# A change to a kernel

A Trainium2 kernel in Tile for eight cores. Each change is traced through the code before it is run; then its result is given, and at the end why.

## The inputs

From the reference program:

~~~python
D_MODEL = 1024
BATCH = 1
SEQ = 1024
DEPTH = 2
N_MIXERS = 4
GROUP_W = D_MODEL // N_MIXERS
CONV_K = 31
S5_CH = 16
S5_GROUPS = GROUP_W // S5_CH
S5_STATE = 64
SHORT_K = 3
DA_HEADS = 4
DA_VDIM = GROUP_W // DA_HEADS
DA_QKDIM = DA_VDIM // 2
ROT_DIM = DA_QKDIM // 4
ROPE_THETA = 500000.0
Q_BLOCK = 128
FFN_HIDDEN = -(-8 * D_MODEL // (3 * 256)) * 256
IN_CONF = 2 * GROUP_W
IN_S5 = GROUP_W
IN_SC = 3 * GROUP_W
IN_DA = 3 * GROUP_W
OFF_S5 = IN_CONF
OFF_SC = OFF_S5 + IN_S5
OFF_DA = OFF_SC + IN_SC
IN_TOTAL = OFF_DA + IN_DA
DEEPNORM_ALPHA = (2.0 * DEPTH) ** 0.25
DEEPNORM_BETA = (8.0 * DEPTH) ** -0.25
LN_EPS = 1e-5
kernel_name = "hybrid_parallel_mixer_encoder"
~~~

The reference program's inputs, by name, type and shape, before any split over the cores:

~~~text
x: bfloat16 [1, 1024, 1024]
w_in: bfloat16 [2, 1024, 2304]
w_out: bfloat16 [2, 1024, 1024]
conf_dw_w: bfloat16 [2, 31, 256]
conf_dw_b: bfloat16 [2, 256]
conf_ln_g: bfloat16 [2, 256]
conf_ln_b: bfloat16 [2, 256]
s5_a_re: bfloat16 [2, 2, 16, 64]
s5_a_im: bfloat16 [2, 2, 16, 64]
s5_log_step: bfloat16 [2, 2, 16]
s5_b_re: bfloat16 [2, 2, 16, 64, 16]
s5_b_im: bfloat16 [2, 2, 16, 64, 16]
s5_c_re: bfloat16 [2, 2, 16, 16, 64]
s5_c_im: bfloat16 [2, 2, 16, 16, 64]
s5_d: bfloat16 [2, 256]
s5_w_glu: bfloat16 [2, 256, 256]
s5_b_glu: bfloat16 [2, 256]
sc_conv_w: bfloat16 [2, 3, 256]
da_lq1: bfloat16 [2, 32]
da_lk1: bfloat16 [2, 32]
da_lq2: bfloat16 [2, 32]
da_lk2: bfloat16 [2, 32]
da_subln_g: bfloat16 [2, 64]
ln1_g: bfloat16 [2, 1024]
ln1_b: bfloat16 [2, 1024]
w_ffn1: bfloat16 [2, 1024, 2816]
w_ffn3: bfloat16 [2, 1024, 2816]
w_ffn2: bfloat16 [2, 2816, 1024]
ln2_g: bfloat16 [2, 1024]
ln2_b: bfloat16 [2, 1024]
~~~

## The kernel

This version passes the check below. Parts that the changes do not touch are left out, as marked.

~~~python
import math
from contextlib import nullcontext
import ml_dtypes
import numpy as np
import concourse.bass as bass
from concourse import mybir
from concourse.replica_groups import get_cc_xor_peer_info
A = mybir.AluOpType
F = mybir.ActivationFunctionType
X = mybir.AxisListType.X
BF = mybir.dt.bfloat16
F32 = mybir.dt.float32
DEPTH = 2
ALPHA = (2.0 * DEPTH) ** 0.25
EPS = 1e-5
GROUPS = [list(range(8))]
FCH = [(0, 512), (512, 512), (1024, 512), (1536, 512), (2048, 512), (2560, 256)]
C_ID, C_AL, C_PM, C_ON, C_EB, C_J31, C_J3, C_MK, C_END = 0, 128, 256, 384, 512, 752, 799, 830, 846
def input_shard_spec():
    return {}
def _const_table():
    t = np.zeros((128, C_END), np.float32)
# ... lines 23 to 66 left out
def _body(tc, nc, ins, outs, pid, cst_d, rope_d, sb, sb2, ring, psb, pso, psa):
    class Pin:
        def __init__(self, eng):
            self.eng, self.on = eng, False
        def __getattr__(self, nm):
            f = getattr(self.eng, nm)
            def call(*a, **k):
                r = f(*a, **k)
                return tc.keep_in_program_order(r) if self.on and nm != "dma_start" else r
            return call
    V, S, G = Pin(nc.vector), Pin(nc.scalar), nc.gpsimd
    class PE:
        pin = False
        def matmul(self, *a, **k):
            r = nc.tensor.matmul(*a, **k)
            return tc.keep_in_program_order(r) if self.pin else r
        def transpose(self, *a, **k):
            r = nc.tensor.transpose(*a, **k)
            return tc.keep_in_program_order(r) if self.pin else r
    T = PE()
    def bank(shape, dt=F32):
        return psb.tile(shape, dt, name="bank", tag="bank")
    def bank_a(shape, dt=F32):
        return psa.tile(shape, dt, name="acc", tag="acc")
    def bank2(shape, dt=F32):
        return psb.tile(shape, dt, name="st", tag="st")
    wq = []
    def wdma(out, in_):
        d = nc.sync.dma_start(out=out, in_=in_)
        if len(wq) >= 2:
            tc.add_manual_dep(
                d.ins, wq[-2].ins.name,
                mybir.DependencyInfo(mybir.DependencyClass.Sync, mybir.DependencyReason.DATA),
                reason="pace",
            )
        wq.append(d)
    cst = sb.tile([128, C_END], BF, name="cst")
    S.dma_start(out=cst[:], in_=cst_d[:, :])
    xr = sb.tile([128, 1024], BF, name="xr", tag="xh")
# ... lines 106 to 109 left out
    ident = cst[:, C_ID:C_ID + 128]
# ... lines 111 to 114 left out
    def ebig(j):
        return cst[0:16, C_EB + (7 - j) * 16:C_EB + (7 - j) * 16 + 128]
    def load_wi(l):
        wi = sb.tile([128, 8, 2304], BF, name="wi", tag="wi")
        src = ins["w_in"][l].rearrange("(k p) e -> p k e", p=128)
        for c0, c1 in ((1792, 2048), (1536, 1792), (2048, 2304), (0, 256), (256, 512), (512, 768),
                       (768, 1024), (1024, 1280), (1280, 1536)):
            wdma(wi[:, :, c0:c1], src[:, :, c0:c1])
        return wi
    def load_wo(l):
        wg = sb.tile([128, 2, 256], BF, name="wg", tag="wg")
        wdma(wg[:], ins["s5_w_glu"][l].rearrange("(t p) e -> p t e", p=128))
        wo = sb.tile([128, 6, 1024], BF, name="wo", tag="wo")
        src = ins["w_out"][l, 0:768].rearrange("(t p) e -> p t e", p=128)
        for t in (0, 2, 4):
            wdma(wo[:, t:t + 2, :], src[:, t:t + 2, :])
        wod = sb.tile([64, 4, 1024], BF, name="wod", tag="wod")
        wdma(wod[:], ins["w_out"][l, 768:1024].rearrange("(h e) d -> e h d", h=4))
        return wg, wo, wod
    def load_chunk(l, f):
        o, w = FCH[f]
        w1 = ring.tile([128, 8, 512], BF, name="w1", tag="w1")
        w3 = ring.tile([128, 8, 512], BF, name="w3", tag="w3")
        w2 = ring.tile([128, 4, 1024], BF, name="w2", tag="w2")
# ... lines 139 to 149 left out
    rope = sb.tile([128, 256], F32, name="rope")
    S.dma_start(out=rope[:], in_=rope_d[bass.ds(pid, 1)].rearrange("o p c -> (o p) c"))
    an = sb.tile([8, 3, 128], BF, name="an")
    for i, nm in enumerate(("s5_a_re", "s5_a_im")):
        S.dma_start(out=an[:, i, 0:64], in_=ins[nm].rearrange("l d (t g) n -> g (l d t) n", t=2)[bass.ds(pid, 1)].rearrange("o a n -> (o a) n"))
    ls = sb.tile([8, 1], BF, name="ls")
    S.dma_start(out=ls[:], in_=ins["s5_log_step"].rearrange("l d (t g) -> g (l d t)", t=2)[bass.ds(pid, 1)].rearrange("o (a u) -> (o a) u", u=1))
    cn = sb.tile([16, 2, 8, 64], BF, name="cn", tag="r2")
    bn = sb.tile([64, 2, 8, 16], BF, name="bn")
    for i, nm in enumerate(("re", "im")):
        S.dma_start(out=bn[:, i], in_=ins["s5_b_" + nm].rearrange("l d (t g) n p -> g n (l d t) p", t=2)[bass.ds(pid, 1)].rearrange("o n a p -> (o n) a p"))
        S.dma_start(out=cn[:, i],
                    in_=ins["s5_c_" + nm].rearrange("l d (t g) p n -> g p (l d t) n", t=2)[bass.ds(pid, 1)].rearrange("o p a n -> (o p) a n"))
    cw = sb.tile([31, 2, 2, 16], BF, name="cw")
    sw = sb.tile([3, 2, 2, 16], BF, name="sw")
    for l in range(DEPTH):
        G.dma_start(out=cw[:, l], in_=ins["conf_dw_w"][l].rearrange("k (t g p) -> g k t p", t=2, g=8)[bass.ds(pid, 1)].rearrange("o k t p -> (o k) t p"))
        G.dma_start(out=sw[:, l], in_=ins["sc_conv_w"][l].rearrange("k (t g p) -> g k t p", t=2, g=8)[bass.ds(pid, 1)].rearrange("o k t p -> (o k) t p"))
    lq = sb.tile([1, 4, 64], BF, name="lq")
    for i, nm in enumerate(("da_lq1", "da_lq2", "da_lk1", "da_lk2")):
        G.dma_start(out=lq[:, i, :], in_=ins[nm].rearrange("l (o d) -> o (l d)", o=1))
    sd = sb.tile([16, 4], BF, name="sd")
    prow = sb.tile([128, 128], BF, name="prow")
    V.memset(prow[:], 0.0)
    onesf = sb.tile([128, 128], F32, name="onesf")
    V.memset(onesf[:], 1.0)
    ones1 = onesf[0:1, :]
    magic = sb.tile([128, 1], F32, name="magic")
    V.memset(magic[:], 12582912.0)
    nmagic = sb.tile([128, 1], F32, name="nmagic")
    V.memset(nmagic[:], -12582912.0)
    mhalf = sb.tile([128, 4], F32, name="mhalf")
    V.memset(mhalf[:], -0.5)
    vsrc = sb.tile([128, 8, 65], BF, name="vsrc")
    V.memset(vsrc[:], 1.0)
    qkd = sb.tile([128, 8, 192], BF, name="qkd")
    V.memset(qkd[64:128, :, :], 0.0)
    V.memset(qkd[64:65, :, 0:128], 1.0)
    Q = [sb.tile([128, 8, 64], BF, name=f"Q{c}") for c in range(2)]
    V.memset(Q[0][:], 0.0)
    V.memset(Q[1][:], 0.0)
    mt = sb.tile([128, 8, 65], BF, name="mt")
    V.memset(mt[:], 0.0)
    yc = sb.tile([128, 4, 128], BF, name="yc")
    ys = sb.tile([128, 4, 128], BF, name="ys")
    V.memset(yc[:], 0.0)
    V.memset(ys[:], 0.0)
    cio = sb.tile([128, 128], F32, name="cio")
    V.tensor_tensor_scan(cio[:], onesf[:], onesf[:], -1.0, op0=A.mult, op1=A.add)
    def load_small():
        nc.sync.dma_start(out=sd[:], in_=ins["s5_d"].rearrange("l (t g p) -> g p (l t)", t=2, g=8)[bass.ds(pid, 1)].rearrange("o p a -> (o p) a"))
        for i, nm in enumerate(("ln1_g", "ln1_b", "ln2_g", "ln2_b")):
            nc.sync.dma_start(out=prow[16 * i:16 * i + 16, :], in_=ins[nm].rearrange("l (k p) -> (l k) p", p=128))
        for i, nm in enumerate(("conf_dw_b", "conf_ln_g", "conf_ln_b", "s5_b_glu")):
            nc.sync.dma_start(out=prow[64 + 4 * i:68 + 4 * i, :], in_=ins[nm].rearrange("l (k p) -> (l k) p", p=128))
        nc.sync.dma_start(out=prow[80:82, 0:64], in_=ins["da_subln_g"][:, :])
    def transpose8(src, gcol=None, bcol=None):
        pt = bank([128, 8, 128], BF)
        for k in range(8):
            T.transpose(pt[:, k, :], src[:, k * 128:(k + 1) * 128], ident)
        dst = sb2.tile([128, 8, 128], BF, name="xT", tag="xT")
        if gcol is None:
            for h in range(0, 8, 4):
                V.tensor_copy(dst[:, h:h + 4, :], pt[:, h:h + 4, :])
# ... lines 214 to 220 left out
        return dst
    T.pin = V.on = S.on = True
    xT = transpose8(xr)
    def prep_rows(pbank):
        ptp = pbank([128, 128], BF)
        T.transpose(ptp[:], prow[:], ident)
        prt = sb.tile([128, 128], F32, name="prt")
        V.tensor_copy(prt[:], ptp[:])
        hbg = sb.tile([128, 4], F32, name="hbg")
        V.tensor_scalar(hbg[:], prt[:, 76:80], 0.5, None, op0=A.mult)
        subg = sb.tile([64, 2], F32, name="subg")
        for l in range(DEPTH):
            li = 0.8 - 0.6 * math.exp(-0.3 * l)
            V.tensor_scalar(subg[:, l:l + 1], prt[0:64, 80 + l:81 + l], 1.0 - li, None, op0=A.mult)
        return prt, hbg, subg
    def pt_(nm, shape, dt=F32):
        return sb.tile(shape, dt, name=nm, tag=nm)
    def tt(E, o, a, b, op):
        E.tensor_tensor(o, a, b, op=op)
    scratch = {}
    def new_scratch(E, *parts):
        scratch[E] = parts
    def cmul(orr, oi, ar, ai, br, bi, shape, E=None):
        E = E or V
        sz = int(np.prod(shape[1:]))
        def tv(i):
            v = scratch[E][i][:, 0:sz]
            if len(shape) == 3:
                return v.rearrange("p (a b) -> p a b", a=shape[1])
            if len(shape) == 4:
                return v.rearrange("p (a b c) -> p a b c", a=shape[1], b=shape[2])
            return v
        tt(E, tv(0), ar, br, A.mult)
        tt(E, tv(1), ai, bi, A.mult)
        tt(E, orr, tv(0), tv(1), A.subtract)
        tt(E, tv(2), ar, bi, A.mult)
        tt(E, tv(3), ai, br, A.mult)
        tt(E, oi, tv(2), tv(3), A.add)
    MAGIC = 12582912.0
    def reduce_(out, k, x):
        V.tensor_scalar(k, x, 1.0 / (2 * math.pi), MAGIC, op0=A.mult, op1=A.add)
        V.tensor_scalar(k, k, MAGIC, None, op0=A.subtract)
        V.scalar_tensor_tensor(out, k, -6.28125, x, op0=A.mult, op1=A.add)
        V.scalar_tensor_tensor(out, k, -0.0019353071795864769, out, op0=A.mult, op1=A.add)
    class Prep:
        W = 8
        def __init__(self, pf):
            self.pf = pf
            self.ap = pt_("ap", [128, 3, 8])
            self.sc = pt_("sc", [128, 18, 8])
            self.r8 = pt_("r8", [128, 8])
        def mul(self, o, a, b):
            tt(V, o, a, b, A.mult)
        def first(self):
            mul, ap, r8 = self.mul, self.ap, self.r8
            V.tensor_copy(an[:, 0:2, 64:128], an[:, 0:2, 0:64])
            V.tensor_copy(an[:, 2, :], ls[:].broadcast_to([8, 128]))
            pa = self.pf[:, 0:24].rearrange("p (i w) -> p i w", i=3)
            for i in range(3):
                T.matmul(pa[:, i, :], lhsT=an[:, i, :], rhs=ident[0:8, 0:8], start=True, stop=True)
            V.tensor_copy(ap[:], pa)
        def second(self):
            mul, ap, r8 = self.mul, self.ap, self.r8
            step, mag, th, kk, rr = (self.sc[:, i, :] for i in range(5))
            t0 = self.sc[:, 9, :]
            S.activation(step, ap[:, 2, :], F.Exp)
            yield
            mul(t0, ap[:, 0, :], step)
            S.activation(mag, t0, F.Exp)
            mul(th, ap[:, 1, :], step)
            lp = pt_("lp", [1, 2, 64])
            V.tensor_tensor(lp[:], lq[:, 0:2, :], lq[:, 2:4, :], op=A.mult)
            le = pt_("le", [1, 2, 2, 2])
            V.tensor_reduce(le[:, 0], lp[:].rearrange("o i (l d) -> o i l d", l=2), axis=X, op=A.add)
            self.lexp = S.activation(le[:, 1], le[:, 0], F.Exp)
            self.le = le
            reduce_(rr, kk, th)
            V.tensor_scalar(t0, rr, 8.0, None, op0=A.mult)
            reduce_(r8[:], kk, t0)
            V.tensor_scalar(rr, rr, 3.1415925, -3.1415925, op0=A.min, op1=A.max)
        def sines(self):
            rr, sn, sh = (self.sc[:, i, :] for i in range(4, 7))
            S.activation(sn, rr, F.Sin)
            S.activation(sh, rr, F.Sin, scale=0.5)
        def trig(self, l, pool, tag):
            d, r8 = P[l], self.r8
            ct, st = pt_("ct", [128, 4, 128]), pt_("st", [128, 4, 128])
            an_ = pool.tile([128, 4, 128], F32, name=tag, tag=tag)
            d["ct"], d["st"] = ct, st
            for a in range(4):
                if a == 2:
                    yield
                S.activation(st[:, a, :], cio[:], F.Copy, scale=r8[:, 4 * l + a:4 * l + a + 1])
            yield
            V.tensor_scalar(ct[:], st[:], 1.0 / (2 * math.pi), MAGIC, op0=A.mult, op1=A.add)
            V.tensor_scalar(ct[:], ct[:], MAGIC, None, op0=A.subtract)
            V.scalar_tensor_tensor(an_[:], ct[:], -6.28125, st[:], op0=A.mult, op1=A.add)
            V.scalar_tensor_tensor(an_[:], ct[:], -0.0019353071795864769, an_[:], op0=A.mult, op1=A.add)
            V.tensor_scalar(an_[:], an_[:], 3.1415925, -3.1415925, op0=A.min, op1=A.max)
            yield
            S.activation(st[:], an_[:], F.Sin)
            d["sin"] = S.activation(ct[:], an_[:], F.Sin, scale=0.5)
        def cosine(self, l):
            ct = P[l]["ct"]
            S.activation(ct[:], ct[:], F.Square)
            S.activation(ct[:], ct[:], F.Identity, bias=onesf[:, 0:1], scale=-2.0)
        def c_stack(self, pb):
            pcn = pb[0:64, 0:256].rearrange("p (i c) -> p i c", i=2)
            for i in range(2):
                for a in range(8):
                    T.transpose(pcn[:, i, a * 16:a * 16 + 16], cn[:, i, a, :], ident[0:16, 0:16])
            cc = pt_("cc", [128, 2, 8, 16])
            ccf = cc[:].rearrange("p i a q -> p i (a q)")
            S.copy(ccf[0:64], pcn)
            S.mul(ccf[64:128, 0], pcn[:, 1], -1.0)
            S.copy(ccf[64:128, 1], pcn[:, 0])
            self.cc = cc
        def b_stack(self):
            bs = pt_("bs", [128, 2, 8, 16])
            S.copy(bs[0:64], bn[:])
            S.copy(bs[64:128, 0], bn[:, 1])
            S.mul(bs[64:128, 1], bn[:, 0], -1.0)
            self.bs = bs
        def lam(self):
            le = self.le
            lam0 = pt_("lam0", [1, 2])
            for l in range(DEPTH):
                li = 0.8 - 0.6 * math.exp(-0.3 * l)
                V.scalar_tensor_tensor(lam0[:, l:l + 1], le[:, 1, 1, l:l + 1], -li, le[:, 1, 0, l:l + 1], op0=A.add, op1=A.subtract)
            pl = self.pf[:, 24:26]
            T.matmul(pl, lhsT=ones1, rhs=lam0[:], start=True, stop=True)
            nlam = pt_("nlam", [128, 2])
            V.tensor_copy(nlam[:], pl)
            for l in range(DEPTH):
                P[l]["nlam"] = nlam[:, l:l + 1]
        def abar(self):
            mul, ap = self.mul, self.ap
            step, mag, th, kk, rr, sn, sh, cm1, cs = (self.sc[:, i, :] for i in range(9))
            t0, t1, t2, t3, pr, den, fr, fi, mm1 = (self.sc[:, i, :] for i in range(9, 18))
            lr, lim = ap[:, 0, :], ap[:, 1, :]
            mul(t0, lr, lr)
            mul(t1, lim, lim)
            tt(V, den, t0, t1, A.add)
            V.reciprocal(den, den)
            rho8 = pt_("rho8", [128, 8])
            mul(t0, mag, mag)
            mul(t1, t0, t0)
            mul(rho8[:], t1, t1)
            V.tensor_scalar(mm1, mag, -1.0, None, op0=A.add)
            yield
            V.scalar_tensor_tensor(cm1, sh, -2.0, sh, op0=A.mult, op1=A.mult)
            V.tensor_scalar(cs, cm1, 1.0, None, op0=A.add)
            PA = pt_("PA", [128, 2, 9, 8])
            Ar, Ai = PA[:, 0], PA[:, 1]
            V.memset(Ar[:, 0, :], 1.0)
            V.memset(Ai[:, 0, :], 0.0)
            mul(Ar[:, 1, :], mag, cs)
            self.Ar, self.Ai, self.rho8, self.fr, self.fi = Ar, Ai, rho8, fr, fi
            mul(Ai[:, 1, :], mag, sn)
            mul(pr, mag, cm1)
            tt(V, pr, pr, mm1, A.add)
            mul(t0, pr, lr)
            mul(t1, Ai[:, 1, :], lim)
            tt(V, t0, t0, t1, A.add)
            mul(fr, t0, den)
            yield
            mul(t2, Ai[:, 1, :], lr)
            mul(t3, pr, lim)
            tt(V, t2, t2, t3, A.subtract)
            mul(fi, t2, den)
        def powers(self):
            Ar, Ai = self.Ar, self.Ai
            cmul(Ar[:, 2, :], Ai[:, 2, :], Ar[:, 1, :], Ai[:, 1, :], Ar[:, 1, :], Ai[:, 1, :], [128, 8])
            for (o, s_, m, w) in ((3, 1, 2, 2), (5, 1, 4, 4)):
                shp = [128, w, 8]
                cmul(Ar[:, o:o + w, :], Ai[:, o:o + w, :], Ar[:, s_:s_ + w, :], Ai[:, s_:s_ + w, :],
                     Ar[:, m, :].unsqueeze(1).broadcast_to(shp), Ai[:, m, :].unsqueeze(1).broadcast_to(shp), shp)
        def b_bar(self):
            bs = self.bs
            bb = pt_("bb", [128, 2, 8, 16])
            shp = [128, 8, 16]
            cmul(bb[:, 0], bb[:, 1], bs[:, 0], bs[:, 1], self.fr.unsqueeze(2).broadcast_to(shp),
                 self.fi.unsqueeze(2).broadcast_to(shp), shp)
            bbb = pt_("bbb", [128, 8, 16], BF)
            S.copy(bbb[:], bb[:, 0])
            self.bb, self.bbb = bb, bbb
        def conv_a(self, l, pf):
            self.wts = []
            for (w, K, J, n0, o, nm) in ((cw, 31, C_J31, 47, 32, "MC"), (sw, 3, C_J3, 31, 128, "MS")):
                pw = pf[0:16, o:o + 2 * n0].rearrange("p (t n) -> p t n", t=2)
                for t in range(2):
                    T.matmul(pw[:, t, :], lhsT=w[:, l, t, :], rhs=cst[0:K, J:J + n0], start=True, stop=True)
                wts = pt_("wts" + nm, [16, 2, n0], BF)
                S.copy(wts[:], pw)
                self.wts.append(wts)
        def conv_b(self, l, pf):
            for (wts, nb, o, nm) in zip(self.wts, (40, 24), (192, 320), ("MC", "MS")):
                pws = pf[:, o:o + 2 * nb].rearrange("p (t n) -> p t n", t=2)
                for j in range(8):
                    T.matmul(pws, lhsT=ebig(j), rhs=wts[:, :, 7 - j:7 - j + nb], start=j == 0, stop=j == 7)
                wsb = pt_("wsb" + nm, [128, 2 * nb])
                S.copy(wsb[:], pws.rearrange("p t b -> p (t b)"))
                M = pt_(nm, [128, 2, nb, 16], BF)
                tt(G, M[:].rearrange("p t b q -> p (t b) q"), wsb[:].unsqueeze(2).broadcast_to([128, 2 * nb, 16]),
                   mask16.unsqueeze(1).broadcast_to([128, 2 * nb, 16]), A.mult)
                P[l][nm] = M
        def expand(self, l, which, dr, E):
            d = P[l]
            if which == "wt":
                if dr == 0:
                    d["wt"] = sb.tile([128, 2, 4, 8, 16], BF, name="wt", tag="wt")
                dst, src, np_, rdir = d["wt"], self.bb, 8, 0
# ... lines 433 to 446 left out
        def decay(self, l):
            rho = pt_("rho", [128, 4, 128])
            S.copy(rho[:], self.rho8[:, 4 * l:4 * l + 4].unsqueeze(2).broadcast_to([128, 4, 128]))
            V.memset(rho[:, :, 0:1], 0.0)
            P[l]["rho"] = rho
        def vec(self, l, Ew, Ev):
            self.cosine(l)
            self.decay(l)
            for which, E in (("wt", Ew), ("vv", Ev)):
                for dr in range(2):
                    self.expand(l, which, dr, E)
        def mat(self, l, pbank):
            d, bbb = P[l], self.bbb
            vv, wt = d["vv"], d["wt"]
            wri = pt_("wri", [128, 2, 4, 128], BF)
            for i in range(2):
                ptw = pbank([128, 4, 128], BF)
                for a in range(4):
                    T.transpose(ptw[:, a, :], wt[:, i, a].rearrange("p j q -> p (j q)"), ident)
                S.copy(wri[:, i], ptw[:])
            d["wri"] = wri
        def skip(self, l, pbank):
# ... lines 469 to 471 left out
            for t in range(2):
                vf = vv[:, 0, t].rearrange("p s q -> p (s q)")
                vb = vv[:, 0, 2 + t].rearrange("p s q -> p (s q)")
                T.matmul(pk[:, t, 0:128], lhsT=bbb[:, 4 * l + 2 + t, :], rhs=vb[:, 16:144], start=True, stop=False, skip_group_check=True)
                T.matmul(pk[:, t, 112:128], lhsT=bbb[:, 4 * l + t, :], rhs=vf[:, 0:16], start=False, stop=False, skip_group_check=True)
                T.matmul(pk[:, t, 128:240], lhsT=bbb[:, 4 * l + t, :], rhs=vf[:, 16:128], start=False, stop=True, skip_group_check=True)
            sdf = pt_("sdf", [16, 4])
            V.tensor_copy(sdf[:], sd[:])
            S.copy(kall[:], pk[:])
            for t in range(2):
                V.scalar_tensor_tensor(kall[:, t, 112:128], ident[0:16, 0:16], sdf[:, 2 * l + t:2 * l + t + 1], pk[:, t, 112:128],
                                       op0=A.mult, op1=A.add)
            self.kall = kall
        def toep(self, l, pbank):
            kall = self.kall
            pm = pbank([128, 2, 128])
            for j in range(8):
                T.matmul(pm[:], lhsT=ebig(j), rhs=kall[:, :, (7 - j) * 16:(7 - j) * 16 + 128], start=j == 0, stop=j == 7)
            mm = pt_("mm", [128, 2, 128], BF)
            S.copy(mm[:], pm[:])
            P[l]["mm"] = mm
    P = [{}, {}]
    def heat(n, after=None):
        with tc.issue_after(after.ins) if after is not None else nullcontext():
            ph = bank2([128, 512])
            for _ in range(n):
                T.matmul(ph[:], lhsT=ident, rhs=cst[:, 0:512], start=True, stop=True)
    def mm8(out, wi, c0, xT, w=128):
        for k in range(8):
            T.matmul(out, lhsT=wi[:, k, c0:c0 + w], rhs=xT[:, k, :], start=k == 0, stop=k == 7)
    def layernorm(acc):
        st6 = sb2.tile([128, 2, 6], F32, name="st6", tag="st6")
        for i in range(2):
            V.bn_stats(st6[:, i, :], acc[i][:])
        mv = sb2.tile([128, 4], F32, name="mv", tag="mv")
        V.bn_aggr(mv[:, 0:2], st6[:].rearrange("p a b -> p (a b)"))
        V.tensor_scalar(mv[:, 2:3], mv[:, 1:2], EPS, None, op0=A.add)
        G.tensor_tensor(mv[:, 3:4], mv[:, 2:3], mhalf[:, 0:1], op=A.pow)
        V.scalar_tensor_tensor(mv[:, 2:3], mv[:, 0:1], -1.0, mv[:, 3:4], op0=A.mult, op1=A.mult)
        return mv
    def normalize(acc, mv, dst):
        S.activation(dst[:, 0:512], acc[0][:], F.Identity, bias=mv[:, 2:3], scale=mv[:, 3:4])
        V.tensor_scalar(dst[:, 512:1024], acc[1][:], mv[:, 0:1], mv[:, 3:4], op0=A.subtract, op1=A.mult)
    def residual(xT_):
        acc = [psa.tile([128, 512], F32, name="acc", tag="acc") for _ in range(2)]
        for k in range(8):
            T.matmul(acc[k // 4][:, (k % 4) * 128:(k % 4) * 128 + 128], lhsT=xT_[:, k, :], rhs=alphaI,
                     start=k % 4 == 0, stop=False, skip_group_check=True)
        return acc
    class QKV:
        def __init__(self, l, wi, xT):
            self.wi, self.xT = wi, xT
            self.t1 = sb.tile([128, 4, 128], BF, name="t1", tag="sa1")
            self.t2 = sb.tile([128, 4, 128], BF, name="t2", tag="sa2")
            self.qsrc = sb.tile([64, 8, 192], BF, name="qsrc", tag="qsrc")
        def proj(self, h):
            pq = bank([128, 2, 128])
            for i in range(2):
                mm8(pq[:, i, :], self.wi, (1792, 1536)[h] + 128 * i, self.xT)
            hs = slice(2 * h, 2 * h + 2)
            shp = [128, 2, 128]
            V.tensor_tensor(self.t2[:, hs], pq[:], rope[:, 128:256].unsqueeze(1).broadcast_to(shp), op=A.mult)
            V.tensor_tensor(self.t1[:, hs], pq[:], rope[:, 0:128].unsqueeze(1).broadcast_to(shp), op=A.mult)
        def rot(self, h):
            pp = bank([128, 2, 128])
            hs = slice(2 * h, 2 * h + 2)
            T.matmul(pp[:], lhsT=perm, rhs=self.t2[:, hs], start=True, stop=False)
            T.matmul(pp[:], lhsT=ident, rhs=self.t1[:, hs], start=False, stop=True)
            q5 = self.qsrc[:].rearrange("p (t hh hf) c -> p t hh hf c", t=2, hh=2)
            for hh in range(2):
                src = pp[64 * hh:64 * hh + 64]
                if h == 0:
                    dst, src = q5[:, :, hh, :, 0:128], src.unsqueeze(2).broadcast_to([64, 2, 2, 128])
                else:
                    dst, src = q5[:, :, hh, :, 128:192], src.rearrange("p t (f c) -> p t f c", f=2)
                if hh == 0:
                    V.tensor_copy(dst, src)
                else:
                    S.copy(dst, src)
        def val(self):
            pv = bank2([128, 4, 64])
            for k in range(8):
                T.matmul(pv[:], lhsT=self.xT[:, k, :], rhs=self.wi[:, k, 2048:2304], start=k == 0, stop=k == 7)
            v4 = vsrc[:].rearrange("p (h f) c -> p h f c", f=2)
            S.copy(v4[:, :, :, 0:64], pv[:].unsqueeze(2).broadcast_to([128, 4, 2, 64]))
        def send(self):
            vd = sb.tile([128, 8, 65], BF, name="vd", tag="vd")
            with tc.collective(replica_groups=GROUPS, shared_outs=[qkd[0:64], vd[:]], sems=2) as cc:
                s1, s2 = cc.sems
                i1 = cc.remote_dma_broadcast_einops(qkd[0:64], self.qsrc[:], remote_sem=s1, rearrange="R p S c -> S p R c")
                i2 = cc.remote_dma_broadcast_einops(vd[:], vsrc[:], remote_sem=s2, rearrange="R p S c -> S p R c")
                cc.wait_inc(s1, i1, acquire=[qkd[0:64]])
                cc.wait_inc(s2, i2, acquire=[vd[:]])
            return vd
    class Z:
        def __init__(self, l, wi, xT):
            self.l, self.wi, self.xT = l, wi, xT
            self.pb = bank if l == 0 else bank2
            self.zsrc = sb.tile([128, 6, 128], BF, name="zsrc", tag="zsrc")
            self.bgt = sb.tile([128, 2, 128], BF, name="bgt", tag="bgt")
        def glu(self, i):
            if i == 0:
                self.pa = self.pb([128, 4, 128])
            for j in (2 * i, 2 * i + 1):
                mm8(self.pa[:, j, :], self.wi, j * 128, self.xT)
            if i == 1:
                tg = sb.tile([128, 2, 128], F32, name="tg", tag="sa3")
                self.tg = tg
                if self.l:
                    self.gate()
        def gate(self):
            tg = self.tg
            S.activation(tg[:], self.pa[:, 2:4, :], F.Tanh, scale=0.5)
            V.scalar_tensor_tensor(self.zsrc[:, 0:2, :], tg[:], 1.0, self.pa[:, 0:2, :], op0=A.add, op1=A.mult)
        def ub(self, i):
            if i == 0:
                self.pu = bank([128, 4, 128])
            for j in (2 * i, 2 * i + 1):
                mm8(self.pu[:, j, :], self.wi, 512 + j * 128, self.xT)
            S.copy((self.zsrc[:, 2:4, :], self.bgt[:])[i], self.pu[:, 2 * i:2 * i + 2, :])
        def cv(self, i):
            if i == 0:
                self.pc = self.pb([128, 4, 128])
                self.cgs = sb.tile([128, 2, 128], F32, name="cgs", tag="cgs")
            for j in (2 * i, 2 * i + 1):
                mm8(self.pc[:, j, :], self.wi, 1024 + j * 128, self.xT)
            if i == 0:
                self.cp = S.copy(self.cgs[:], self.pc[:, 0:2, :])
            else:
                V.tensor_tensor(self.zsrc[:, 4:6, :], self.cgs[:], self.pc[:, 2:4, :], op=A.mult)
        def send(self):
            zud = sb.tile([128, 6, 128], BF, name="zud", tag="zud")
            with tc.collective(replica_groups=GROUPS, shared_outs=[zud[:]], sems=1) as cc:
                (s3,) = cc.sems
                i3 = cc.remote_dma_broadcast_einops(zud[:], self.zsrc[:], remote_sem=s3, rearrange="R (S p) t c -> S (R p) t c",
                                                    sizes={"p": 16})
                cc.wait_inc(s3, i3, acquire=[zud[:]])
            return zud
    class Attn:
        def __init__(self, l, vd):
            self.l, self.vd = l, vd
            V.tensor_copy(Q[0][0:32], qkd[0:32, :, 128:192])
            S.copy(Q[1][32:64], qkd[32:64, :, 128:192])
            self.qf = [Q[c][:].rearrange("p r c -> p (r c)") for c in range(2)]
            self.nmx = sb.tile([128, 8, 2], F32, name="nmx", tag="nmx")
            self.pT = sb.tile([128, 2304], BF, name="pT", tag="pT")
            self.pos = {}
            self.ysrc = sb.tile([64, 8, 64], BF, name="ysrc", tag="zsrc")
        def sl(self, i):
            return i % 2, slice(i // 2 * 128, i // 2 * 128 + 128)
        def scores(self, i):
            c, qs = self.sl(i)
            for h in range(2):
                pS = psa.tile([128, 4, 128], F32, name="acc", tag="acc")
                T.matmul(pS[:], lhsT=self.qf[c][:, qs], rhs=qkd[:, 4 * h:4 * h + 4, 0:128], start=True, stop=True)
                V.tensor_reduce(self.nmx[:, i, h:h + 1], pS[:].rearrange("p a b -> p (a b)"), axis=X, op=A.max, negate=True)
            V.tensor_tensor(mt[:, i, 64:65], self.nmx[:, i, 0:1], self.nmx[:, i, 1:2], op=A.min)
        def probs(self, i):
            c, qs = self.sl(i)
            if i % 4 == 0:
                pmo = pso.tile([128, 388], F32, name="po", tag="po")
                self.pos[i // 4] = (pmo[:, 0:260].rearrange("p (c q e) -> p c q e", c=2, q=2), pmo[:, 260:388])
            pmx = self.pos[i // 4][1]
            T.matmul(pmx[0:65, :], lhsT=mt[:, i, :], rhs=ident, start=True, stop=True)
            S.copy(self.qf[c][64:65, qs], pmx[64:65, :])
            o = (i % 2) * 1024
            pT = self.pT[:, o:o + 1024].rearrange("p (r q) -> p r q", r=8)
            for g in range(2):
                pST = bank2([128, 4, 128])
                for r in range(4):
                    T.matmul(pST[:, r, :], lhsT=qkd[:, 4 * g + r, 0:128], rhs=self.qf[c][:, qs], start=True, stop=True)
                S.activation(pT[:, 4 * g:4 * g + 4, :], pST[:], F.Exp, scale=32.0 ** -0.5)
        def values(self, i):
            c, qt = i % 2, i // 2
            o = (i % 2) * 1024
            pT = self.pT[:, o:o + 1024].rearrange("p (r q) -> p r q", r=8)
            for r in range(8):
                self.last = T.matmul(self.pos[i // 4][0][:, c, qt % 2, :], lhsT=pT[:, r, :], rhs=self.vd[:, r, :], start=r == 0, stop=r == 7)
        def epilogue(self, h):
            po, l = self.pos[h][0], self.l
            rz = sb.tile([128, 2, 2], F32, name="rz", tag=f"rz{h}")
            V.reciprocal(rz[:], po[:, :, :, 64])
            V.tensor_scalar(rz[:, 1, :], rz[:, 1, :], P[l]["nlam"], None, op0=A.mult)
            oo = sb.tile([128, 2, 2, 64], F32, name="oo", tag=f"sa{h}")
            V.tensor_tensor(oo[:], po[:, :, :, 0:64], rz[:].unsqueeze(3).broadcast_to([128, 2, 2, 64]), op=A.mult)
            V.tensor_tensor(oo[:, 0], oo[:, 0], oo[:, 1], op=A.add)
            ms = sb.tile([128, 2, 2], F32, name="ms", tag=f"ms{h}")
# ... lines 659 to 663 left out
        def scale(self, h):
            on = sb.tile([128, 2, 64], BF, name="on", tag=f"on{h}")
            V.tensor_tensor(on[:], self.oo[:, 0], self.ms[:, 1, :].unsqueeze(2).broadcast_to([128, 2, 64]), op=A.mult)
            self.on = on
        def finish(self, h):
            pto = bank([64, 2, 128], BF)
            for qt in range(2):
                T.transpose(pto[:, qt, :], self.on[:, qt, :], ident)
            V.tensor_scalar(self.ysrc[:, 4 * h:4 * h + 4].rearrange("p a b -> p (a b)"), pto[:].rearrange("p a b -> p (a b)"),
                            subg[:, self.l:self.l + 1], None, op0=A.mult)
    class Chan:
        def __init__(self, l, zud):
            self.d, self.zud = P[l], zud
            self.msrc = sb.tile([128, 6, 128], BF, name="msrc", tag="qsrc")
        def s5_in(self):
            d, zud = self.d, self.zud
            pw1, pw2 = bank([128, 4, 128]), bank([128, 4, 128])
            for i, pw in enumerate((pw1, pw2)):
                for a in range(4):
                    u = zud[:, 2 + a % 2, :]
                    if a >= 2:
                        u = u[:, ::-1]
                    T.matmul(pw[:, a, :], lhsT=d["wri"][:, i, a, :], rhs=u, start=True, stop=True)
            r1 = sb.tile([128, 4, 128], F32, name="r1", tag="wt")
            r2 = sb.tile([128, 4, 128], F32, name="r2", tag="r2")
            V.tensor_tensor(r1[:], pw1[:], d["ct"][:], op=A.mult)
            S.copy(r2[:, 2:4], pw2[:, 2:4])
            for E, src, h in ((G, r2, slice(2, 4)), (V, pw2, slice(0, 2))):
                E.tensor_tensor(r2[:, h], src[:, h], d["st"][:, h], op=A.mult)
                E.tensor_tensor(r1[:, h], r1[:, h], r2[:, h], op=A.add)
            self.r1, self.r2 = r1, r2
        def s5_scan(self):
            d, r1, r2 = self.d, self.r1, self.r2
            for E, h in ((V, slice(0, 2)), (G, slice(2, 4))):
                fl = lambda t: t[:, h].rearrange("p a c -> p (a c)")
                V.tensor_tensor_scan(fl(r2), fl(d["rho"]), fl(r1), 0.0, op0=A.mult, op1=A.add)
                E.tensor_tensor(yc[:, h, 1:128], r2[:, h, 0:127], d["ct"][:, h, 0:127], op=A.mult)
                if E is G:
                    G.tensor_scalar(r2[:, h], r2[:, h], -1.0, None, op0=A.mult)
                    G.tensor_tensor(ys[:, h, 1:128], r2[:, h, 0:127], d["st"][:, h, 0:127], op=A.mult)
                else:
                    V.scalar_tensor_tensor(ys[:, h, 1:128], r2[:, h, 0:127], -1.0, d["st"][:, h, 0:127], op0=A.mult, op1=A.mult)
        def conv(self):
            d, zud, msrc = self.d, self.zud, self.msrc
            pcv = bank([128, 4, 128])
            for (o, M, nd, base) in ((0, d["MC"], 2, 0), (2, d["MS"], 1, 4)):
                for t in range(2):
                    order = [0] + [x for x in range(-nd, nd + 1) if x]
                    for ix, dl in enumerate(order):
                        lo, hi = max(0, -dl), 128 - max(0, dl)
                        s = (nd - dl) * 8
                        T.matmul(pcv[:, o + t, lo:hi], lhsT=M[:, t, s:s + 8, :].rearrange("p b q -> p (b q)"),
# ... lines 716 to 719 left out
        def s5_out(self):
            d, zud, msrc = self.d, self.zud, self.msrc
            py = bank([128, 2, 128])
            for t in range(2):
                T.matmul(py[:, t, :], lhsT=d["mm"][:, t, :], rhs=zud[:, 2 + t, :], start=True, stop=False)
                for a in (t, 2 + t):
                    o = 16 if a < 2 else 0
# ... lines 727 to 732 left out
            y0 = sb.tile([128, 2, 128], F32, name="y0", tag="sa2")
            y1 = sb.tile([128, 2, 128], F32, name="y1", tag="sa3")
            S.activation(y0[:], py[:], F.Square)
            V.scalar_tensor_tensor(y1[:], y0[:], 1.0 / 0.044715, py[:], op0=A.add, op1=A.mult)
            S.activation(y1[:], y1[:], F.Tanh, scale=0.044715 * math.sqrt(2.0 / math.pi))
            V.scalar_tensor_tensor(msrc[:, 2:4, :], y1[:], 1.0, py[:], op0=A.add, op1=A.mult)
        def send(self):
            mdst = sb.tile([128, 6, 128], BF, name="mdst", tag="mdst")
            with tc.collective(replica_groups=GROUPS, shared_outs=[mdst[:]], sems=1) as cc:
                (s1,) = cc.sems
                i1 = cc.remote_dma_broadcast_einops(mdst[:], self.msrc[:], remote_sem=s1,
                                                    rearrange="R (S p) t c -> S (R p) t c", sizes={"p": 16})
                cc.wait_inc(s1, i1, acquire=[mdst[:]])
            return mdst
    class Own:
        def __init__(self, l, mdst, bgt, wog):
            self.l, self.mdst, self.bgt, self.wog = l, mdst, bgt, wog
        def first(self):
            l, mdst = self.l, self.mdst
            wg = self.wog[0]
            zc = sb.tile([128, 2, 128], BF, name="zc", tag="zc")
            for t in range(2):
                V.tensor_scalar(zc[:, t, :], mdst[:, t, :], prt[:, 64 + 2 * l + t:65 + 2 * l + t], None, op0=A.add)
            pmn = bank([128, 128])
            for t in range(2):
# ... lines 758 to 762 left out
            xc = sb.tile([128, 2, 128], F32, name="xc", tag="xc")
            V.tensor_tensor(xc[:], zc[:], pmn[:].unsqueeze(1).broadcast_to([128, 2, 128]), op=A.subtract)
            sq = sb.tile([128, 2, 128], BF, name="sq", tag="sq")
            G.tensor_tensor(sq[:], xc[:], xc[:], op=A.mult)
            ycs = sb.tile([128, 2, 128], BF, name="ycs", tag="ycs")
            G.tensor_tensor(ycs[:], self.bgt[:], mdst[:, 4:6, :], op=A.mult)
            tgl = sb.tile([128, 2, 128], F32, name="tgl", tag="sa2")
# ... lines 770 to 772 left out
        def second(self):
# ... lines 774 to 777 left out
            rs = sb.tile([128, 2], F32, name="rs", tag="rs")
            V.tensor_scalar(rs[:, 0:1], pvr[:], EPS, None, op0=A.add)
            G.tensor_tensor(rs[:, 1:2], rs[:, 0:1], mhalf[:, 0:1], op=A.pow)
            dg = sb.tile([128, 128], F32, name="dg", tag="dg")
            G.tensor_scalar(dg[:], ident, rs[:, 1:2], None, op0=A.mult)
            G.tensor_scalar(tgl[:], tgl[:], 0.25, 0.25, op0=A.mult, op1=A.add)
            ybs = sb.tile([128, 2, 128], BF, name="ybs", tag="ybs")
            G.tensor_tensor(ybs[:], tgl[:], mdst[:, 2:4, :], op=A.mult)
            self.dg, self.ybs = dg, ybs
        def third(self):
            l, xc = self.l, self.xc
            prs = bank([128, 128])
            T.matmul(prs[:], lhsT=onesf[:], rhs=self.dg[:], start=True, stop=True)
            V.tensor_tensor(xc[:], xc[:], prs[:].unsqueeze(1).broadcast_to([128, 2, 128]), op=A.mult)
            ta = sb.tile([128, 2, 128], F32, name="ta", tag="sa3")
# ... lines 793 to 797 left out
            yas = sb.tile([128, 2, 128], BF, name="yas", tag="yas")
            V.tensor_tensor(yas[:], ta[:], xc[:], op=A.mult)
            self.yas = yas
        def project(self, acc, yy, ko):
            for t in range(2):
                for h in range(2):
                    T.matmul(acc[h][:], lhsT=yy[:, t, :], rhs=self.wog[1][:, ko + t, h * 512:h * 512 + 512], start=False, stop=False,
                             skip_group_check=True)
    warm = sb.tile([1, 2], F32, name="warm")
    def preload(func, after):
        with tc.issue_after(after.ins):
            S.activation(warm[:, 1:2], onesf[0:1, 0:1], func)
    chunks = {}
    wog = wi1 = None
    for l in range(DEPTH):
        wi = wi0 if l == 0 else wi1
        T.pin = l == 0
        qk, z = QKV(l, wi, xT), Z(l, wi, xT)
        bgt = z.bgt
        if l == 0:
            pf = pso.tile([128, 512], F32, name="po", tag="po")
            pcb = pso.tile([128, 512], BF, name="po", tag="po")
            cv2 = sb.tile([128, 2, 256], F32, name="cv2", tag="r2")
            new_scratch(V, cv2[:, 0], cv2[:, 1], *(sb.tile([128, 256], F32, name=t, tag=t)[:] for t in ("xc", "yas")))
            new_scratch(G, *(sb2.tile([128, 288], F32, name=t, tag=t)[:] for t in ("sa", "hT") for _ in range(2)))
            prep = Prep(pf)
            qk.proj(0)
            prep.first()
            sec = prep.second()
            next(sec)
            qk.rot(0)
            for _ in sec:
                pass
            qk.proj(1)
            trig = prep.trig(0, sb, "xh")
            next(trig)
            next(trig)
            qk.rot(1)
            prep.sines()
            qk.val()
            vd = qk.send()
            z.glu(0)
            prep.conv_a(0, pf)
            next(trig)
            z.glu(1)
            prep.conv_b(0, pf)
            prep.b_stack()
            ab = prep.abar()
            next(ab)
            next(trig, None)
            at = Attn(l, vd)
            S.activation(warm[:, 1:2], onesf[0:1, 0:1], F.Exp)
            at.scores(0)
            z.ub(0)
            next(ab)
            at.scores(1)
            for _ in ab:
                pass
            at.probs(0)
            z.gate()
            prep.lam()
            prep.c_stack(pcb)
            z.ub(1)
            load_small()
            wog = load_wo(0)
            for f in range(3):
                chunks[0, f] = load_chunk(0, f)
            wi1 = load_wi(1)
            at.scores(2)
            at.probs(1)
            at.values(0)
            z.cv(0)
            prep.powers()
            at.scores(3)
            at.probs(2)
            at.values(1)
            z.cv(1)
            zud = z.send()
            ch = Chan(l, zud)
            prep.b_bar()
            prep.cosine(0)
            prep.expand(0, "vv", 0, G)
            at.scores(4)
            at.probs(3)
            at.values(2)
            prep.expand(0, "wt", 0, V)
            prep.expand(0, "vv", 1, G)
            at.scores(5)
            at.probs(4)
            at.values(3)
            prep.expand(0, "wt", 1, V)
            prep.decay(0)
            ch.conv()
            at.scores(6)
            at.epilogue(0)
            at.probs(5)
            at.values(4)
            prep.mat(0, bank)
            at.scores(7)
            at.scale(0)
# ... lines 898 to 901 left out
            ch.s5_in()
            prep.skip(0, bank)
            at.probs(7)
            at.values(6)
            prep.toep(0, bank)
            ch.s5_scan()
            at.values(7)
# ... lines 909 to 916 left out
        else:
            for h in range(2):
                qk.proj(h)
            qk.rot(0)
            qk.val()
            qk.rot(1)
            vd = qk.send()
            for f in (z.glu, z.ub, z.cv):
                for i in range(2):
                    f(i)
            preload(F.Exp, z.cp)
            zud = z.send()
            fin_t = sb.tile([128, 10, 1024], BF, name="wi", tag="wi")
            for i, nm in enumerate(("ln2_g", "ln2_b")):
                nc.sync.dma_start(out=fin_t[:, 8 + i, :], in_=ins[nm][l].partition_broadcast(128))
            at, ch = Attn(l, vd), Chan(l, zud)
            T.pin = True
            at.scores(0)
            at.scores(1)
# ... lines 936 to 975 left out
        ydst = sb.tile([64, 8, 64], BF, name="ydst", tag="ydst")
# ... lines 977 to 990 left out
        T.pin = False
        heat(6, lm)
        mv = layernorm(acc)
        xh = sb.tile([128, 1024], BF, name="xh", tag="xh")
# ... lines 995 to 998 left out
        def up(f):
# ... lines 1000 to 1007 left out
            sa = sb2.tile([128, 4, 128], BF, name="sa", tag="sa")
            silus.append(S.activation(sa[:, 0:n, :], p1[:, 0:n, :], F.Silu))
            hT = sb2.tile([128, 4, 128], BF, name="hT", tag="hT")
            V.tensor_tensor(hT[:, 0:n, :], sa[:, 0:n, :], p3[:, 0:n, :], op=A.mult)
            return hT
        def down(f, hT):
            o, w = FCH[f]
            w2 = chunks.pop((l, f))[2]
            n = w // 128
            last = f == len(FCH) - 1
            for (h, j) in ([(h, j) for h in range(2) for j in range(n)] if last else
                           [(h, j) for j in range(n) for h in range(2)]):
                lm = T.matmul(acc[h][:], lhsT=hT[:, j, :], rhs=w2[:, j, h * 512:h * 512 + 512], start=False,
                              stop=last and j == n - 1, skip_group_check=True)
            if last and l == 0:
                heat(6, lm)
# ... lines 1024 to 1026 left out
        for f in range(len(FCH)):
# ... lines 1028 to 1036 left out
            if l == 0 and f == 1:
                for c in range(2):
                    V.memset(Q[c][64:65], 0.0)
                ctmp = sb.tile([128, 4, 288], F32, name="ctmp", tag="pT")
# ... lines 1041 to 1052 left out
        if l == 0:
            xh = sb.tile([128, 1024], BF, name="xh", tag="xh")
            normalize(acc, mv, xh)
            xT = transpose8(xh, 32 + l * 8, 48 + l * 8)
        else:
            xf = ring.tile([128, 1024], F32, name="w1", tag="w1")
            fin = sb.tile([128, 1024], BF, name="xh", tag="xh")
# ... lines 1060 to 1084 left out
~~~

## The check

Each version is built for the chip and then run in the instruction-level simulator with its race detector on. The run must end, and the outputs must be finite and agree with the reference within bounds. A version can fail by a data race, a semaphore race, a deadlock, NaN or inf, wrong values, a read of memory that it has not written, or a refusal by the build. The simulator fills memory that was never written with NaN and refuses most reads of bytes that still belong to an earlier tile. Tile gives a tile its slot at its first write; tiles of one tag take their slots in the order in which the code first writes them, while other ready work may be reordered; a deadlock over slots is found when the kernel is built. The race detector takes semaphore waits and drains, with what follows from them, as order. Queue order serves between TensorE's matmuls and transposes, except in the row-tile case below; on another engine it does not order a compute instruction's write after an earlier compute instruction's read, whatever the distance. It also counts as data races, when nothing orders them, two engines on one PSUM bank and 32-partition quadrant, reads included; two matmuls from different row tiles of one tiling mode into one bank and quadrant; and two Pool instructions in which different Q7 cores both read or both write the same 16 partitions, the cores being counted from each operand's start partition. A wait on an engine's compute instruction covers its earlier compute instructions. Most reads of SBUF or PSUM bytes last written under another tensor's name are refused, padding included.

## Change 1, to the kernel above

~~~diff
--- before.py
+++ after.py
@@ -257,11 +257,13 @@
         tt(E, tv(3), ai, br, A.mult)
         tt(E, oi, tv(2), tv(3), A.add)
     MAGIC = 12582912.0
-    def reduce_(out, k, x):
-        V.tensor_scalar(k, x, 1.0 / (2 * math.pi), MAGIC, op0=A.mult, op1=A.add)
-        V.tensor_scalar(k, k, MAGIC, None, op0=A.subtract)
-        V.scalar_tensor_tensor(out, k, -6.28125, x, op0=A.mult, op1=A.add)
-        V.scalar_tensor_tensor(out, k, -0.0019353071795864769, out, op0=A.mult, op1=A.add)
+    def reduce_(out, k, x, tmp):
+        G.tensor_scalar(k, x, 1.0 / (2 * math.pi), MAGIC, op0=A.mult, op1=A.add)
+        G.tensor_scalar(k, k, MAGIC, None, op0=A.subtract)
+        G.tensor_scalar(tmp, k, -6.28125, None, op0=A.mult)
+        G.tensor_scalar(k, k, -0.0019353071795864769, None, op0=A.mult)
+        G.tensor_tensor(out, tmp, x, op=A.add)
+        G.tensor_tensor(out, out, k, op=A.add)
     class Prep:
         W = 8
         def __init__(self, pf):
@@ -294,10 +296,10 @@
             V.tensor_reduce(le[:, 0], lp[:].rearrange("o i (l d) -> o i l d", l=2), axis=X, op=A.add)
             self.lexp = S.activation(le[:, 1], le[:, 0], F.Exp)
             self.le = le
-            reduce_(rr, kk, th)
-            V.tensor_scalar(t0, rr, 8.0, None, op0=A.mult)
-            reduce_(r8[:], kk, t0)
-            V.tensor_scalar(rr, rr, 3.1415925, -3.1415925, op0=A.min, op1=A.max)
+            reduce_(rr, kk, th, self.sc[:, 10, :])
+            G.tensor_scalar(t0, rr, 8.0, None, op0=A.mult)
+            reduce_(r8[:], kk, t0, self.sc[:, 10, :])
+            G.tensor_scalar(rr, rr, 3.1415925, -3.1415925, op0=A.min, op1=A.max)
         def sines(self):
             rr, sn, sh = (self.sc[:, i, :] for i in range(4, 7))
             S.activation(sn, rr, F.Sin)
@@ -611,7 +613,7 @@
         def __init__(self, l, vd):
             self.l, self.vd = l, vd
             V.tensor_copy(Q[0][0:32], qkd[0:32, :, 128:192])
-            S.copy(Q[1][32:64], qkd[32:64, :, 128:192])
+            V.tensor_copy(Q[1][32:64], qkd[32:64, :, 128:192])
             self.qf = [Q[c][:].rearrange("p r c -> p (r c)") for c in range(2)]
             self.nmx = sb.tile([128, 8, 2], F32, name="nmx", tag="nmx")
             self.pT = sb.tile([128, 2304], BF, name="pT", tag="pT")
@@ -830,32 +832,29 @@
                 pass
             qk.proj(1)
             trig = prep.trig(0, sb, "xh")
+            qk.rot(1)
             next(trig)
             next(trig)
-            qk.rot(1)
-            prep.sines()
             qk.val()
             vd = qk.send()
+            prep.sines()
             z.glu(0)
             prep.conv_a(0, pf)
             next(trig)
-            z.glu(1)
-            prep.conv_b(0, pf)
             prep.b_stack()
             ab = prep.abar()
-            next(ab)
             next(trig, None)
             at = Attn(l, vd)
             S.activation(warm[:, 1:2], onesf[0:1, 0:1], F.Exp)
             at.scores(0)
-            z.ub(0)
+            z.glu(1)
             next(ab)
             at.scores(1)
-            for _ in ab:
-                pass
+            next(ab)
+            z.ub(0)
             at.probs(0)
             z.gate()
-            prep.lam()
+            prep.conv_b(0, pf)
             prep.c_stack(pcb)
             z.ub(1)
             load_small()
@@ -866,8 +865,11 @@
             at.scores(2)
             at.probs(1)
             at.values(0)
+            for _ in ab:
+                pass
             z.cv(0)
             prep.powers()
+            prep.lam()
             at.scores(3)
             at.probs(2)
             at.values(1)
~~~

### Trace

1. Hunks in order.
 - `reduce_`: four VectorE ops become six Pool ops, with a new operand `tmp`.
 - `second`: calls pass `self.sc[:, 10, :]`; the times-8 and the clamp move to `G`. SBUF only, [128, 8] fp32 slices of `sc`, and `r8`.
 - `Attn.__init__`: the copy into `Q[1][32:64]` goes from ScalarE to VectorE, in both layers.
 - Layer 0 order, first part: `qk.rot(1)` goes before two `next(trig)`; `prep.sines()` goes after `qk.send()`; `z.glu(1)` moves between `scores(0)` and `scores(1)`; `z.ub(0)` moves after `scores(1)`; the `abar` pieces shift later; `prep.conv_b(0, pf)` lands after `z.gate()`, where `prep.lam()` stood. PSUM tags touched: `bank`, `po`.
 - Layer 0 order, second part: the rest of `ab` comes after `values(0)`, and `prep.lam()` after `prep.powers()`. `lam` touches `pf`, a `po` tile.

2. `reduce_` on Pool. Are the operands legal? `k`, `x`, `tmp` and `out` are slices of `sc` or `r8`, all `pt_` tiles in SBUF, so Pool never meets PSUM here. Pool already runs two-op `tensor_scalar` in the printed code (`tgl`, 0.25 and 0.25). Each Q7 core works on its own 16 partitions and every operand starts at partition 0, so no core reads another's rows.

3. Who writes `tmp` before it is read? Row 10 of `sc` is written by `G.tensor_scalar(tmp, k, -6.28125, ...)` and read two ops later. Row 10 is `t1` in `abar`, first written there by `mul(t1, lim, lim)`, which runs later; Tile tracks the write-after-read across engines. Row 9 is `t0`: its `mul(t0, ap[:, 0, :], step)` is consumed by `Exp` before `G` overwrites it, also tracked. In the second call x is row 9, k is row 3, tmp is row 10 and out is `r8`: no alias.

4. Do the values change? `k` is stored in fp32 after adding 12582912.0, so the rounding to an integer survives. -6.28125 is -201/32, so its product with a small integer is exact, and adding `x` gives the same value as the fused form. The last correction is a rounded product and then an add, which differs from the old op by at most a last-place effect. The clamp to 3.1415925 stays. No wrong values arise here.

5. `Q[1][32:64]` on VectorE: one SBUF input and an SBUF output, both starting at partition 32, bf16 to bf16. Readers go through `self.qf[1]` on TensorE and wait under Tile. This closes at `V.tensor_copy(Q[1][32:64], qkd[32:64, :, 128:192])`.

6. The `bank` tag in the new order. `pa` is first written in `glu(0)` and last read in `gate`; `pu` is first written in `ub(0)` and last read in `ub(1)`; `pc` is first written in `cv(0)`. `rot(1)` finishes before `pa`. Between `glu(0)` and `gate` only `pu` joins `pa`, in the old and new orders alike. `conv_b` and `c_stack` use `po` tiles, so two `bank` slots suffice.

7. The `abar` generator has two yields. The first `next` gives `den`, `rho8` and `mm1`; the second gives `cm1` through `fr`; the rest gives `fi`. In the new order these run after `scores(0)` and `glu(1)`, after `scores(1)`, and after `values(0)`. The second piece reads `sh` and `sn`, written by `sines` well before. `powers` needs `Ar[:, 1]` and `Ai[:, 1]`, ready after piece two; `b_bar` needs `fi`, ready after piece three and called later. Closed.

8. The `po` tag. The first three layer 0 `po` tiles by first write are:
 - `pf`, first written by `prep.first` (`T.matmul(pa[:, i, :], ...)`);
 - `pmo`, made and first written in `probs(0)` because `i % 4 == 0`;
 - `pcb`, first written by the transposes in `prep.c_stack(pcb)`.
 
 In the old order `prep.lam()` stood just before `c_stack`. Its `pl = self.pf[:, 24:26]` matmul and the copy into `nlam` were the last uses of `pf`, so `pcb` could take that slot. In the new order `lam` follows `c_stack`, `ub(1)`, `scores(2)`, `probs(1)`, `values(0)`, `cv(0)` and `powers`. Does `pcb` have any slot when `c_stack` starts?

9. How many slots has `po`? The pool creation is in the left-out `kernel` lines, but PSUM has eight 2 KiB banks and each PSUM tile here is padded to one bank. The passing version bounds the pools.
 - `pa` and `pu` lived together in `bank` there (`ub(0)` before `gate`), so `psb` needs at least 2 slots. The pool's slots apply to each tag, and `st` is the second tag of `psb`: 4 banks at least.
 - `residual` makes two live `acc` tiles: 2 banks at least.
 - `pf` and `pmo` live together (old `lam` came after `probs(0)`): 2 `po` banks at least.
 
 The sum is 4 + 2 + 2 = 8, all there is. So `po` has exactly 2 slots.

10. Slots by hand. `pf` takes slot 0. `pmo` takes slot 1 at `probs(0)`, and is held until `epilogue(0)` has read `self.pos[0]`, after `scores(6)`. At `c_stack`, `pcb` needs a slot. Slot 1 cannot be free: `values(0)` to `values(3)`, all still to come, write `pmo`. Slot 0 needs `pf` released, which depends on all its accessors, including `lam`'s matmul and `V.tensor_copy(nlam[:], pl)`.

11. Can `lam` be hoisted above `c_stack`? Its data (`le`, `ones1`) is ready early. However, `T.pin = l == 0` is true here, and `PE.matmul` and `PE.transpose` both return through `tc.keep_in_program_order(r)`. `lam`'s matmul therefore stays behind the `c_stack` transposes on TensorE. `values(0)` is pinned behind `c_stack` too. So the first transpose into `pcb` waits for `pf` to be released, the release waits for `lam`, and `lam` waits for that transpose. The cycle has no exit on any schedule.

12. Remaining places. `conv_b` still reads `wts` from `conv_a` and writes `pf` columns 192 onward before `c_stack`, so it is not part of the cycle. `cn` and `cv2` share tag `r2`; `cv2` is first written in `powers`, still after `c_stack` reads `cn`. `nlam` is first read in `epilogue(0)`, after the new place of `lam`. The left-out lines 898 to 901 and 909 to 916 come later and cannot free the slot.

13. Weighing. The Pool rewrite and the VectorE copy close. The move of `prep.lam()` past `prep.c_stack(pcb)` makes a third `po` tile necessary while only two banks exist, with TensorE order pinned. Slot allocation happens when the kernel is built, so this is met before any simulated instruction. The forecast is a deadlock over the `po` slots, found by the build.

Verdict before the run: it deadlocks (chance of passing: 3 in 100).

### Result

The version deadlocked.

~~~text
concourse.bass_interp.DeadlockException: Deadlock detected!
Tile po_204 (needed by I-473, InstMatmult from kernel.py::84) is waiting for a slot of tag 'po' (without tag= or offset=, a tile's tag is its name) of pool 'pso' (bufs=2); all of that tag's slots are held by po_203, po_432.
Tile wi_555 (needed by I-556, InstDMACopy from kernel.py::95) is waiting for a slot of tag 'wi' (without tag= or offset=, a tile's tag is its name) of pool 'one' (bufs=1); all of that tag's slots are held by wi_123.
If the tiles on a line above must be live at the same time, raise bufs= for their tag or give some of them another tag.
Core 0, ins I-474, InstMatmult from kernel.py::84 deadlocked waiting for instruction I-473, InstMatmult from kernel.py::84 to start in instruction I-474
Core 0, ins I-475, InstMatmult from kernel.py::84 deadlocked waiting for instruction I-473, InstMatmult from kernel.py::84 to start in instruction I-475
~~~

## Trying a fix

Steps 8 to 11 hold. `po_204` is `pcb`; `po_203` is `pf`, kept for the late `prep.lam()`, and `po_432` is `pmo`. I-473, from line 84, is the first `c_stack` transpose. The `wi_555` line follows: `wi_123` still has its `cv` readers behind that stop.

~~~diff
--- before.py
+++ after.py
@@ -856,4 +856,5 @@
             z.gate()
             prep.conv_b(0, pf)
+            prep.lam()
             prep.c_stack(pcb)
             z.ub(1)
@@ -870,5 +871,4 @@
             z.cv(0)
             prep.powers()
-            prep.lam()
             at.scores(3)
             at.probs(2)
~~~

`prep.lam()` again runs after `conv_b` and before `c_stack`, so every access to `pf` precedes the first write of `pcb`, and two `po` slots suffice. Its inputs `le` and `ones1` come from earlier code, and its matmul is a closed group in columns 24 to 26. No tile is added. What remains is a fault in the Pool rewrite or the shifted `abar` pieces that the build stop hid; their operands and order recount cleanly, so a pass is likely. Chance of passing: 91 in 100.

The patched version passed the check.

The run confirms that closing `pf` before `pcb` is first written frees the slot; as one run of the whole version, it tests no hunk alone, and the patched version was not run on a chip. The patch cures the fault. It gives up only the new place of `prep.lam()`; the Pool rewrite, the VectorE copy and the other moves stay. Directly after `at.probs(0)` would be another place for the call.

## Why change 1 failed

A tile's slot is released only after all its accessors, so under a pinned TensorE order TensorE's last use of a tile must come before the first write of the tile that is to take its slot, where TensorE makes that write too. The rule follows from Tile's slot allocation, the pinned order in the code and the message. In the passing kernel `prep.lam()` stood just before `prep.c_stack(pcb)`, so `pf` was finished when `pcb` needed its slot.

On a chip. The build stops while the instructions are being ordered, so no program exists and nothing reaches a chip.

The trace in hindsight. Steps 8 to 11 decided the case and hold. Step 9 did not see the pool's line and derived "exactly 2 slots" from 4 + 2 + 2 = 8 banks; the message confirms it with "bufs=2". Step 11 settled from `T.pin` that the scheduler cannot lift `lam` over `c_stack`; the message does not show `lam`'s matmul itself. The trace did not foresee the `wi` line, likely a consequence. The failing run stopped in the build and left the closings of steps 2 to 7 untested; the patched version keeps those edits and passed, though no run tested one alone.

To carry over. When a change moves the last use of a tile later in a pinned order, list the tiles of its tag by first write and last use, and check that in that order no new tile's first write comes ahead of the last use that would free its slot.
